# A change to a kernel

A Trainium2 kernel in Tile. Each change is traced through the code before it is run; then its result is given, and at the end why.

## The inputs

From the reference program:

~~~python
D_MODEL = 1024
BATCH = 1
SEQ = 1024
DEPTH = 1
CTX_LEN = 256
GRID_W = 64
EPS = 1e-6
N_MOD = 6
A_WIDTH = D_MODEL
A_GROUPS = 8
A_GROUP_DIM = A_WIDTH // A_GROUPS
A_CHUNK = 128
B_HEADS = 4
B_DK = D_MODEL // 2 // B_HEADS
B_DV = D_MODEL // B_HEADS
B_QK_WIDTH = B_HEADS * B_DK
B_V_WIDTH = B_HEADS * B_DV
GATE_RANK = 16
GATE_TEMP = 16.0
GLA_CHUNK = 64
D_FF = ((8 * D_MODEL // 3 + 255) // 256) * 256
IN_SIZES = (A_WIDTH, A_WIDTH, B_QK_WIDTH, B_QK_WIDTH, B_V_WIDTH, B_V_WIDTH,
            GATE_RANK, GATE_RANK, D_MODEL, D_MODEL)
kernel_name = "hybrid_gmlp_gla_diffusion_block"
_first_inputs = setup_inputs
_narrow_inputs = setup_inputs
~~~

The reference program's inputs, by name, type and shape:

~~~text
x: float32 [1, 1024, 1024]
c: float32 [1, 1024]
ctx: float32 [1, 256, 1024]
c_ctx: float32 [1024]
w_ada: float32 [1, 1024, 6144]
b_ada: float32 [1, 6144]
norm1_g: float32 [1, 1024]
w_in: float32 [1, 1024, 7200]
ln_v_g: float32 [1, 1024]
ln_v_b: float32 [1, 1024]
w_spatial: float32 [1, 8, 128, 128]
b_spatial: float32 [1, 8, 128]
w_alpha_f: float32 [1, 16, 512]
b_alpha_f: float32 [1, 512]
w_alpha_b: float32 [1, 16, 512]
b_alpha_b: float32 [1, 512]
gla_norm_g: float32 [1, 1024]
w_branch_a: float32 [1, 1024, 1024]
w_branch_b: float32 [1, 1024, 1024]
w_out: float32 [1, 1024, 1024]
norm2_g: float32 [1, 1024]
w_ffn_in: float32 [1, 1024, 5632]
w_ffn_out: float32 [1, 2816, 1024]
final_norm_g: float32 [1024]
~~~

## The kernel

This version passes the check below. Parts that the changes do not touch are left out, as marked.

~~~python
from contextlib import ExitStack
import concourse.bass as bass
import concourse.tile as tile
from concourse import mybir
from concourse.masks import make_identity
from concourse._compat import with_exitstack
F32 = mybir.dt.float32
F32R = mybir.dt.float32r
U32 = mybir.dt.uint32
AF = mybir.ActivationFunctionType
ALU = mybir.AluOpType
AX = mybir.AxisListType
PSUM = bass.MemoryType.PSUM
P = 128
T = 1024
TC = 256
D = 1024
KT = D // P
NT = T // P
NTC = TC // P
HEADS = 4
DV = 256
EPS = 1e-6
C_U, C_V, C_Q, C_K, C_VV, C_R, C_AF, C_GA, C_GB = 0, 1024, 2048, 2560, 3072, 4096, 5120, 5152, 6176
DFF = 2816
NF = DFF // P
@with_exitstack
def block_kernel(
    ctx: ExitStack,
    tc: tile.TileContext,
    x,
    c,
    ctx_in,
    c_ctx,
    w_ada,
    b_ada,
    norm1_g,
# ... lines 38 to 52 left out
    w_ffn_out,
    final_norm_g,
    out,
):
# ... lines 57 to 61 left out
    cst = ctx.enter_context(tc.tile_pool(name="cst", bufs=1))
    slots = ctx.enter_context(tc.tile_pool(name="slots", bufs=40))
    wraw = ctx.enter_context(tc.tile_pool(name="wraw", bufs=3))
    wspl = ctx.enter_context(tc.tile_pool(name="wspl", bufs=4))
    scope = ctx.enter_context(ExitStack())
    small = scope.enter_context(tc.tile_pool(name="small", bufs=2))
    dram = ctx.enter_context(tc.tile_pool(name="dram", bufs=1, space=bass.MemoryType.DRAM))
    psm = ctx.enter_context(tc.tile_pool(name="psm", bufs=4, space=PSUM))
    psg = ctx.enter_context(tc.tile_pool(name="psg", bufs=4, space=PSUM))
    uid = [0]
    def nm(s):
        uid[0] += 1
        return f"{s}_{uid[0]}"
    def slot(shape, dt=F32):
        return slots.tile(shape, dt, tag="s", name=nm("s"))
    def bank(shape=(P, 512)):
        return psm.tile(list(shape), F32, tag="m", name=nm("m"))
    def gbank(shape=(P, 512)):
        return psg.tile(list(shape), F32, tag="g", name=nm("g"))
    def f(ap):
        return ap.bitcast(F32)
    ident = cst.tile([P, P], F32, name="ident")
    make_identity(nc, ident)
    prow_c = cst.tile([16, P], F32, name="prow_c")
    nc.sync.dma_start(prow_c[0:8, :], c[0].rearrange("(k p) -> k p", p=P))
    nc.sync.dma_start(prow_c[8:16, :], c_ctx.rearrange("(k p) -> k p", p=P))
    prow = cst.tile([48, P], F32, name="prow")
# ... lines 89 to 94 left out
    for n2 in range(2):
        nc.gpsimd.dma_start(brow[n2], b_ada[0:1, n2 * 1024:(n2 + 1) * 1024])
    sel = cst.tile([1, 4], F32, name="sel")
    nc.vector.memset(sel[:, 0:2], 1.0)
    nc.vector.memset(sel[:, 2:4], 0.0)
    ones = cst.tile([P, P], F32, name="ones")
    nc.vector.memset(ones, 1.0)
    nhalf = cst.tile([P, 8], F32, name="nhalf")
    nc.vector.memset(nhalf, -0.5)
    mtmp = slot([P, 2, P])
    mask_up = cst.tile([P, P], U32, name="mask_up")
    mask_lo = cst.tile([P, P], U32, name="mask_lo")
    nc.gpsimd.affine_select(out=mtmp[:, 0, :], in_=ones, pattern=[[1, P]], compare_op=ALU.is_ge, fill=0.0, base=0, channel_multiplier=-1)
    nc.gpsimd.affine_select(out=mtmp[:, 1, :], in_=ones, pattern=[[-1, P]], compare_op=ALU.is_ge, fill=0.0, base=0, channel_multiplier=1)
    nc.vector.tensor_copy(mask_up, mtmp[:, 0, :])
    nc.vector.tensor_copy(mask_lo, mtmp[:, 1, :])
    gab = slot([P, KT, 32])
    nc.gpsimd.dma_start(gab, w_in[:, C_AF:C_AF + 32].rearrange("(k p) f -> p k f", p=P))
    wg = slot([P, 512])
    nc.gpsimd.memset(wg, 0.0)
    for d, wa in enumerate((w_alpha_f[0], w_alpha_b[0])):
        for q in range(3):
            nc.gpsimd.dma_start(wg[64 * d + 16 * q:64 * d + 16 * q + 16, :], wa)
    wsc = slot([P, 2, 512], F32R)
    wgt, scanm = wsc[:, 0, :], wsc[:, 1, :]
    sm = slot([P, 512])
    nc.gpsimd.memset(sm, 1.0)
    nc.gpsimd.memset(sm.rearrange("p (c t) -> p c t", t=64)[:, :, 0:1], 0.0)
    nc.gpsimd.tensor_copy(scanm, sm)
    attzt = slot([P, 2, 512])
    nc.gpsimd.memset(attzt, 0.0)
    attz = [attzt[:, i, :] for i in range(2)]
    ptp = gbank()
    nc.tensor.transpose(ptp[:, :16], prow_c, ident[:16, :16])
    cs = cst.tile([P, KT, 2], F32, name="cs")
# ... lines 130 to 133 left out
    cs4 = cst.tile([P, KT, 4], F32R, name="cs4")
    nc.vector.tensor_copy(cs4[:, :, 0:2], cs)
    nc.vector.tensor_sub(cs4[:, :, 2:4], cs, f(cs4[:, :, 0:2]))
    pcol = cst.tile([P, 48], F32, name="pcol")
    n1c, n2c, lngc, lnbc, glac = (pcol[:, 8 * i:8 * i + 8] for i in range(5))
    bac = (pcol[:, 40:44], pcol[:, 44:48])
    def rstd_of(ss, n, width):
        r = small.tile([P, 8], F32, tag="rstd", name=nm("rstd"), bufs=6)
        nc.vector.tensor_scalar(r[:, :n], ss, 1.0 / width, EPS, op0=ALU.mult, op1=ALU.add)
        nc.gpsimd.tensor_tensor(r[:, :n], r[:, :n], nhalf[:, :n], op=ALU.pow)
        return r
    def rms_scaled(xt, dst=None):
        if dst is None:
            dst = slot([P, D])
        ss = small.tile([P, 1], F32, tag="ss", name=nm("ss"), bufs=4)
        nc.scalar.activation(dst, xt, AF.Square, accum_out=ss)
        r = rstd_of(ss, 1, D)
        nc.vector.tensor_scalar(dst, xt, r[:, 0:1], None, op0=ALU.mult)
        return dst
    def modulate_T(xn_tiles, ks, dst, scale, shift, flip):
        n = P * len(xn_tiles)
        pt = gbank()
        for i, k in enumerate(ks):
            for j, xt in enumerate(xn_tiles):
                nc.tensor.transpose(pt[:, i * n + j * P:i * n + (j + 1) * P], xt[:, k * P:(k + 1) * P], ident)
        for i, k in enumerate(ks):
            src, hi_ap, lo_ap = pt[:, i * n:(i + 1) * n], dst(0, k), dst(1, k)
            raw = small.tile([P, 512], F32, tag="raw", name=nm("raw"), bufs=4)
            nc.scalar.activation(hi_ap, src, AF.Identity, bias=shift(k), scale=scale(k))
            nc.vector.tensor_scalar(raw[:, :n], src, scale(k), shift(k), op0=ALU.mult, op1=ALU.add)
            (nc.gpsimd if flip(k) else nc.vector).tensor_sub(lo_ap, raw[:, :n], f(hi_ap))
    class Fm:
        def __init__(self, halves=2):
            self.t = [[[] for _ in range(KT // 2)] for _ in range(2)]
            for _ in range(halves):
                self.more()
        def more(self):
            for part in range(2):
                for k in range(KT // 2):
                    self.t[part][k].append(slot([P, 2, 512], F32R))
        def get(self, part, k, t0, n):
            h, o = divmod(t0, 512)
            return self.t[part][k // 2][h][:, k % 2, o:o + n]
    def normed(xs, fm_get, scale, shift):
        for t0 in range(0, len(xs), 4):
            grp = xs[t0:t0 + 4]
            w = P * len(grp)
            each = 512 // w
            for k in range(0, KT, each):
                modulate_T(grp, range(k, k + each), lambda part, k: fm_get(part, k, t0 * P, w), scale, shift, lambda k: k % 2 == 1)
    hc = [[slot([P, 4, TC], F32R) for _ in range(2)] for _ in range(2)]
    def hc_get(part, k, t0, n):
        return hc[part][k // 4][:, k % 4, t0:t0 + n]
    lo_sub = [None]
    def split_w(raw, shape, pool=None):
        if pool is None:
            hi = wspl.tile(shape, F32R, tag="w", name=nm("whi"))
            lo = wspl.tile(shape, F32R, tag="w", name=nm("wlo"))
        else:
            hi, lo = slot(shape, F32R), slot(shape, F32R)
        nc.scalar.copy(hi, raw)
        lo_sub[0] = nc.vector.tensor_sub(lo, raw, f(hi)).ins
        return hi, lo
    def raw_w(shape):
        return wraw.tile(shape, F32, tag="r", name=nm("wr"))
    first = [None]
    def load_in_order(dst, src):
        if first[0] is None:
            first[0] = nc.sync.dma_start(dst, src).ins
        else:
            with tc.issue_after(first[0]):
                first[0] = nc.sync.dma_start(dst, src).ins
    nload = [0]
    def load_w(dst, src):
        nload[0] += 1
        if nload[0] <= 3:
            load_in_order(dst, src)
        else:
            with tc.issue_after(first[0]):
                nc.sync.dma_start(dst, src)
    def load_fm(w, c0):
        raw = raw_w([P, KT, P])
        load_w(raw, w[:, c0:c0 + P].rearrange("(k p) f -> p k f", p=P))
        return split_w(raw, [P, KT, P])
    PASS = ((0, 0), (0, 1), (1, 0))
    def mm_fm(ps, ws, get, t0, n, nk=KT):
        for k in range(nk):
            for i, (a, b) in enumerate(PASS):
                nc.tensor.matmul(ps, ws[a][:, k, :], get(b, k, t0, n), start=k == 0 and i == 0, stop=k == nk - 1 and i == 2)
    def tm_unit(w, c0, get, nt, evac):
        banks = [bank((P, 2, 256)) for _ in range(nt // 2)]
        for kh in range(2):
            raw = raw_w([P, 4, 256])
            load_w(raw, w[kh * 512:(kh + 1) * 512, c0:c0 + 256].rearrange("(k p) f -> p k f", p=P))
            ws = split_w(raw, [P, 4, 256])
            for tp, ps in enumerate(banks):
                for j in range(2):
                    for k in range(4):
                        for i, (a, b) in enumerate(PASS):
                            nc.tensor.matmul(
                                ps[:, j, :], get(b, 4 * kh + k, (2 * tp + j) * P, P), ws[a][:, k, :],
                                start=kh == 0 and j == 0 and k == 0 and i == 0, stop=kh == 1 and k == 3 and i == 2, skip_group_check=True,
                            )
                if kh == 1:
                    evac(ps, tp)
    def fm_unit(w, c0, get, evac, halves=(0, 1)):
        ws = load_fm(w, c0)
        for h in halves:
            ps = bank()
            mm_fm(ps, ws, get, h * 512, 512)
            evac(ps, h)
        return ws
    def rows_of(src, n):
        tiles = []
        for t in range(n):
            xt = slot([P, D])
            load_in_order(xt, src[t * P:(t + 1) * P, :])
            tiles.append(xt)
        return tiles
    pada = [bank((4, 512)) for _ in range(4)]
    for n2 in range(2):
        for h in range(2):
            nc.tensor.matmul(pada[2 * n2 + h], sel, brow[n2][:, h * 512:(h + 1) * 512], start=True, stop=False)
    graw = raw_w([P, KT, P])
    nc.vector.memset(graw, 0.0)
    for k in range(KT):
        for n2 in range(2):
            w = slot([P, 1024])
            load_in_order(w, w_ada[k * P:(k + 1) * P, n2 * 1024:(n2 + 1) * 1024])
            ws = split_w(w, [P, 1024], pool=True)
            for h in range(2):
                for a in range(2):
# ... lines 266 to 278 left out
    def aft_evac(dst, ps):
        nc.scalar.copy(dst, ps)
        for d in range(2):
            sl = slice(64 * d + 32, 64 * d + 64)
            nc.vector.tensor_sub(dst[sl], ps[sl], f(dst[sl]))
# ... lines 284 to 293 left out
    sh1 = cst.tile([P, 8, 2], F32, name="sh1")
    s1 = cst.tile([P, 8, 2], F32, name="s1")
# ... lines 296 to 302 left out
    msk = small.tile([P, 2, 2], F32, tag="msk", name="msk", bufs=1)
# ... lines 304 to 313 left out
    ps = bank()
# ... lines 315 to 321 left out
        ps = bank()
        mm_fm(ps[:, :TC], ws, hc_get, 0, TC)
        nc.scalar.copy(kc[:, h, :], ps[:, :TC])
        def evac(ps, tp, h=h):
            if h == 0:
                xl.extend(rows_of(x, NT))
                xl[:4] = [rms_scaled(t) for t in xl[:4]]
            for j in range(2):
                nc.scalar.copy(vc[j][:, h, :], ps[:, j, :])
# ... lines 331 to 336 left out
    def log_gates(d, pieces):
# ... lines 338 to 352 left out
        lt = small.tile([P, T // 64], F32, tag="lt", name=nm("lt"), bufs=4)
        nc.vector.tensor_copy(lt, e.rearrange("p (c t) -> p c t", t=64)[:, :, 63 if d == 0 else 0])
        return e, gt, lt
    def gates(d, pieces):
        e, gt, lt = log_gates(d, pieces)
        e4 = e.rearrange("p (s c t) -> p s c t", c=2, t=64)[:, :, d, :]
        l2 = lt.rearrange("p (s c) -> p s c", c=2)[:, :, d]
        nc.vector.tensor_sub(e4, e4, l2.unsqueeze(2).to_broadcast([P, NT, 64]))
        nc.scalar.activation(gt, e, AF.Exp, scale=1.0 / 16)
        nc.scalar.activation(e, e, AF.Exp, scale=-1.0 / 16)
        return lt, gt, e
    def kv_products(kmat, sls, vs):
        ptr = gbank()
        kt = small.tile([P, 2, P], F32, tag="kt", name=nm("kt"), bufs=2)
        for j, sl in enumerate(sls):
            nc.tensor.transpose(ptr[:, j * P:(j + 1) * P], kmat[:, sl], ident)
        nc.scalar.copy(kt[:, :len(sls), :], ptr[:, :P * len(sls)])
        pkv = gbank((P, 2, DV))
        for j, vt in enumerate(vs):
            nc.tensor.matmul(pkv[:, j, :], kt[:, j, :], vt, start=j == 0, stop=True, skip_group_check=True)
        return pkv
    def seq(n):
        return slice(n * P, (n + 1) * P)
    aft = slot([P, T], F32R)
    for h in range(2):
        ps = bank()
# ... lines 379 to 381 left out
    def gate_b(h):
        for fo in (2 * h, 2 * h + 1):
            def evac(ps, hf, fo=fo):
                sl = slice(hf * 512, (hf + 1) * 512)
                sr = small.tile([P, 512], F32, tag="raw", name=nm("sr"), bufs=4)
                nc.scalar.activation(sr, ps, AF.Silu)
                nc.vector.tensor_mul(braw[fo][:, sl], braw[fo][:, sl], sr)
            fm_unit(w_in, C_R + fo * P, hT.get, evac)
    def head_gates(h):
        eqs, eks, dec = [], [], []
        for d in range(2):
            lt, eq, ek = gates(d, [(h, aft[:, o:o + 512], o) for o in (0, 512)])
            eqs.append(eq)
            eks.append(ek)
            dc = small.tile([P, NT], F32, tag="dec", name=nm("dec"), bufs=4)
            nc.vector.tensor_add(dc[:, :NT - 1], lt[:, 1:2 * NT - 2:2], lt[:, 2:2 * NT:2])
            nc.vector.tensor_copy(dc[:, NT - 1:NT], lt[:, 0:1] if d == 0 else lt[:, 2 * NT - 1:2 * NT])
            nc.scalar.activation(dc, dc, AF.Exp, scale=1.0 / 16)
            dec.append(dc)
        return eqs, eks, dec
    def head_products(h, eqs, eks):
        def times(es, scale):
            def evac(ps, hf):
                for e in es:
                    sl = e[:, hf * 512:(hf + 1) * 512]
                    nc.vector.scalar_tensor_tensor(sl, ps, scale, sl, op0=ALU.mult, op1=ALU.mult)
            return evac
        v = [slot([P, 4, DV]) for _ in range(2)]
        tm_unit(w_in, C_VV + h * DV, hT.get, NT, lambda ps, tp: nc.scalar.copy(v[tp // 2][:, 2 * (tp % 2):2 * (tp % 2) + 2, :], ps))
        fm_unit(w_in, C_K + h * P, hT.get, times(eks, 1.0))
        fm_unit(w_in, C_Q + h * P, hT.get, times(eqs, float(P) ** -0.5))
        return v
    def head(h, qq, kk, dec, v, between):
        def vt(n):
            return v[n // 4][:, n % 4, :]
        last = [None]
        def in_order(emit):
            if last[0] is None:
                last[0] = emit().ins
            else:
                with tc.issue_after(last[0]):
                    last[0] = emit().ins
        store = [[slot([P, 4, DV]) for _ in range(2)] for _ in range(2)]
        def mst(d, n):
            return store[d][n // 4][:, n % 4, :]
# ... lines 427 to 432 left out
        def keys_T(d, ns):
            ptr = gbank()
            kt = small.tile([P, 2, P], F32, tag="kt", name=nm("kt"), bufs=2)
            def emit():
                for j, n in enumerate(ns):
                    r = nc.tensor.transpose(ptr[:, j * P:(j + 1) * P], kk[d][:, seq(n)], ident)
                return r
            in_order(emit)
            nc.scalar.copy(kt[:, :len(ns), :], ptr[:, :P * len(ns)])
            return kt
        def advance(d, ns, kt):
            pkv = gbank((P, 2, DV))
            def emit():
                for j, n in enumerate(ns):
                    r = nc.tensor.matmul(pkv[:, j, :], kt[:, j, :], vt(n), start=j == 0, stop=True, skip_group_check=True)
                return r
            in_order(emit)
            for j, n in enumerate(ns):
                n2 = n + 1 - 2 * d
                t = small.tile([P, DV], F32, tag="nst", name=nm("nst"), bufs=3)
                nc.vector.tensor_add(t, pkv[:, j, :], mst(d, n))
                nc.vector.tensor_scalar(mst(d, n2), t, dec[d][:, min(n, n2):min(n, n2) + 1], None, op0=ALU.mult)
        kts = []
        for i in range(len(groups) + 1):
            if i < len(groups):
                kts.append(keys_T(*groups[i]))
            if i >= 1:
                advance(*groups[i - 1], kts[i - 1])
        between()
        rb = [slot([P, T]) for _ in range(2)]
        def scores(hf):
            for d, mask in ((0, mask_up), (1, mask_lo)):
                pa = gbank((P, 4, P))
                def emit():
                    for j in range(4):
                        sl = seq(4 * hf + j)
                        r = nc.tensor.matmul(pa[:, j, :], kk[d][:, sl], qq[d][:, sl], start=j == 0, stop=True, skip_group_check=True)
                    return r
                in_order(emit)
                nc.vector.copy_predicated(
                    out=attz[d].rearrange("p (s i) -> p s i", i=P), mask=mask.unsqueeze(1).to_broadcast([P, 4, P]), data=pa
                )
            att = small.tile([P, 4, P], F32, tag="raw", name=nm("att"), bufs=4)
            nc.vector.tensor_add(att.rearrange("p s i -> p (s i)"), attz[0], attz[1])
            return att
        def outputs(jp, att):
            po = gbank((P, 2, DV))
            def emit():
                for j in range(2):
                    n = 2 * jp + j
                    nc.tensor.matmul(po[:, j, :], qq[1][:, seq(n)], mst(1, n), start=j == 0, stop=False, skip_group_check=True)
                    nc.tensor.matmul(po[:, j, :], qq[0][:, seq(n)], mst(0, n), start=False, stop=False, skip_group_check=True)
                for j in range(2):
                    n = 2 * jp + j
                    r = nc.tensor.matmul(po[:, j, :], att[:, n % 4, :], vt(n), start=False, stop=True, skip_group_check=True)
                return r
            in_order(emit)
            on = small.tile([P, 2, DV], F32, tag="raw", name=nm("on"), bufs=4)
            ss = small.tile([P, 2], F32, tag="ss2", name=nm("ss2"))
# ... lines 492 to 497 left out
        def outputs_T(jp, on):
            pt = gbank((P, 2, DV))
            def emit():
                for fo in range(2):
                    for j in range(2):
                        r = nc.tensor.transpose(pt[:, fo, j * P:(j + 1) * P], on[:, j, fo * P:(fo + 1) * P], ident)
                return r
            in_order(emit)
            for fo in range(2):
                nc.vector.tensor_scalar(rb[fo][:, 2 * jp * P:2 * (jp + 1) * P], pt[:, fo, :], glac[:, 2 * h + fo:2 * h + fo + 1], None, op0=ALU.mult)
        atts = [scores(0), scores(1)]
        ons = []
        for jp in range(5):
            if jp < 4:
                ons.append(outputs(jp, atts[jp // 2]))
            if jp >= 1:
                outputs_T(jp - 1, ons[jp - 1])
# ... lines 515 to 517 left out
    for d in range(2):
        ek, _, lt = log_gates(d, [(h, aftc, h * TC) for h in range(HEADS)])
        left = small.tile([P, 2 * NT], F32, tag="left", name=nm("left"), bufs=1)
# ... lines 521 to 523 left out
        ek3 = ek.rearrange("p (c t) -> p c t", t=64)
        nc.vector.tensor_sub(ek3, left.unsqueeze(2).to_broadcast([P, 2 * NT, 64]), ek3)
        nc.scalar.activation(ek, ek, AF.Exp, scale=1.0 / 16)
        nc.vector.tensor_mul(ek, ek, kc.rearrange("p h t -> p (h t)"))
        dc = small.tile([P, HEADS], F32, tag="dcc", name=nm("dcc"))
        nc.scalar.activation(dc, t2[:, :, d].rearrange("p (h n) -> p h n", n=NTC)[:, :, 1 - d], AF.Exp, scale=1.0 / 16)
        order = (0, 1) if d == 0 else (1, 0)
        for h in range(HEADS):
            pkv = kv_products(ek, [seq(2 * h + n) for n in order], [vc[n][:, h, :] for n in order])
            m = small.tile([P, DV], F32, tag="nst", name=nm("nst"), bufs=3)
# ... lines 534 to 536 left out
    for h in range(HEADS):
        now, ahead = ahead, None
        def between():
            global_next.append(head_gates(h + 1) if h + 1 < HEADS else None)
        global_next = []
        head(h, *now, v, between)
        ahead = global_next[0]
        if ahead:
            v = head_products(h + 1, *ahead[:2])
    def split_act(raw):
        hi, lo = slot([P, T], F32R), slot([P, T], F32R)
        nc.scalar.copy(hi, raw)
        nc.vector.tensor_sub(lo, raw, f(hi))
        return hi, lo
    bs = []
# ... lines 552 to 554 left out
    def act_get(lst):
        return lambda part, k, t0, n: lst[k][part][:, t0:t0 + n]
    def ada_cols(chunk, dst):
        acc = slot([P, D])
        nc.vector.memset(acc, 0.0)
        nc.gpsimd.dma_start(acc[0:1, :], b_ada[0:1, chunk * D:(chunk + 1) * D])
        for k in range(KT):
            w = raw_w([P, D])
# ... lines 563 to 565 left out
        for hf in range(2):
            pb = gbank((P, 4, P))
            nc.tensor.matmul(pb, ones, acc[:, hf * 512:(hf + 1) * 512], start=True, stop=True)
            t = small.tile([P, 4, P], F32, tag="raw", name=nm("adat"), bufs=4)
            nc.vector.tensor_mul(t, pb, ident.unsqueeze(1).to_broadcast([P, 4, P]))
            nc.vector.tensor_reduce(dst[:, 4 * hf:4 * hf + 4], t, axis=AX.X, op=ALU.add)
    def row_of(col):
        row = slot([P, D])
        for hf in range(2):
            pb = gbank((P, 4, P))
            for j in range(4):
                k = 4 * hf + j
                nc.tensor.matmul(pb[:, j, :], col[:, k:k + 1].to_broadcast([P, P]), ident, start=j == 0, stop=True, skip_group_check=True)
            nc.vector.tensor_copy(row[:, hf * 512:(hf + 1) * 512], pb.rearrange("p j i -> p (j i)"))
        return row
    mods = [cst.tile([P, 8], F32, name=f"mod{i}") for i in range(4)]
    ada = (step for i in range(4) for step in ada_cols(2 + i, mods[i]))
    y = []
    for fo in range(KT):
        sg = slot([P, T])
        fm_unit(w_in, C_GB + fo * P, hT.get, lambda ps, hf: nc.scalar.activation(sg[:, hf * 512:(hf + 1) * 512], ps, AF.Sigmoid))
        [next(ada, None) for _ in range(3 if fo else 0)]
        def evac(ps, hf):
            sl = slice(hf * 512, (hf + 1) * 512)
            nc.vector.tensor_mul(sg[:, sl], ps, sg[:, sl])
        fm_unit(w_branch_b, fo * P, act_get(bs), evac)
        [next(ada, None) for _ in range(2)]
        y.append(sg)
    next(ada, None)
    g1, sh2, s2, g2 = mods
    nc.vector.tensor_scalar(s2, s2, 1.0, None, op0=ALU.add)
    nc.vector.tensor_mul(s2, s2, n2c)
# ... lines 598 to 600 left out
    for hf in range(2):
        pt = gbank((P, 4, P))
        for j in range(4):
            nc.tensor.transpose(pt[:, j, :], wsp[:, 4 * hf + j, :], ident)
        nc.scalar.copy(wspT[:, 4 * hf:4 * hf + 4, :], pt)
    bsp = slot([P, 8, P])
    nc.gpsimd.dma_start(bsp.rearrange("p g q -> p (g q)"), b_spatial[0].rearrange("g q -> (g q)").partition_broadcast(P))
    for hf in range(2):
        pb = gbank((P, 4, P))
        nc.tensor.matmul(pb, ones, wspT[:, 4 * hf:4 * hf + 4, :], start=True, stop=True)
        for j in range(4):
            g = 4 * hf + j
            nc.vector.scalar_tensor_tensor(bsp[:, g, :], pb[:, j, :], lnbc[:, g:g + 1], bsp[:, g, :], op0=ALU.mult, op1=ALU.add)
    KH = NF // 2
    lh, rh = slice(0, 512), slice(512, 1024)
    wsum = [{n: dram.tile([P, 512], F32, name=f"ws{n}{k}", tag=f"ws{n}{k}") for n in ("T1", "T2", "T3", "T4")} for k in range(KH)]
    def weight_sums():
        for k in range(KH):
            top, low = slot([P, D]), slot([P, D])
            nc.sync.dma_start(top, w_ffn_out[k * P:(k + 1) * P, :])
            nc.sync.dma_start(low, w_ffn_out[(k + KH) * P:(k + KH + 1) * P, :])
            b11, b12, b21, b22 = top[:, lh], top[:, rh], low[:, lh], low[:, rh]
            nc.vector.tensor_sub(b12, b22, b12)
            nc.vector.tensor_add(b11, b12, b11)
# ... lines 625 to 631 left out
    stats = small.tile([P, NT, 4, 6], F32, tag="bst", name="bst", bufs=1)
    for gp in range(4):
        def evac(ps, tp):
            t = vg[gp][tp // 2][:, 2 * (tp % 2):2 * (tp % 2) + 2, :]
            nc.scalar.activation(t, ps, AF.Gelu)
            for j in range(2):
                nc.vector.bn_stats(stats[:, 2 * tp + j, gp, :], t[:, j, :])
        [next(wsums, None) for _ in range(3)]
        tm_unit(w_in, C_V + gp * 256, hT.get, NT, evac)
    mv = small.tile([P, NT, 2], F32, tag="mv", name="mv", bufs=1)
    for tt in range(NT):
        nc.vector.bn_aggr(mv[:, tt, :], stats[:, tt])
    r = rstd_of(mv[:, :, 1], NT, 1.0)
    shift = small.tile([P, NT], F32, tag="shift", name="shift", bufs=1)
    nc.vector.scalar_tensor_tensor(shift, mv[:, :, 0], -1.0, r, op0=ALU.mult, op1=ALU.mult)
    for gp in range(4):
        for tt in range(NT):
            t = vg[gp][tt // 4][:, tt % 4, :]
            if tt % 2:
                nc.scalar.activation(t, t, AF.Identity, bias=shift[:, tt:tt + 1], scale=r[:, tt:tt + 1])
            else:
                nc.vector.tensor_scalar(t, t, mv[:, tt, 0:1], r[:, tt:tt + 1], op0=ALU.subtract, op1=ALU.mult)
    as_ = [None] * KT
    late = {}
    for g in range(8):
        halves = []
        def evac(ps, hf):
            u = small.tile([P, 512], F32, tag="raw", name=nm("u"), bufs=4)
            nc.scalar.activation(u, ps, AF.Gelu)
            halves.append(u)
        fm_unit(w_in, C_U + g * P, hT.get, evac)
        if g < 4:
            as_[g] = slot([P, T], F32R), slot([P, T], F32R)
        elif g < 7:
            late[g] = slot([P, T])
        for hf in range(2):
            pm = gbank((P, 4, P))
            for j in range(4):
                nc.tensor.matmul(
                    pm[:, j, :], vg[g // 2][hf][:, j, (g % 2) * P:(g % 2) * P + P], wspT[:, g, :], start=j == 0, stop=True, skip_group_check=True
                )
            mx = small.tile([P, 4, P], F32, tag="raw", name=nm("mx"), bufs=4)
            nc.vector.scalar_tensor_tensor(mx, pm, lngc[:, g:g + 1], bsp[:, g, :].unsqueeze(1).to_broadcast([P, 4, P]), op0=ALU.mult, op1=ALU.add)
            mx = mx.rearrange("p s i -> p (s i)")
            sl = slice(hf * 512, (hf + 1) * 512)
            a = late[g][:, sl] if g in late else mx
            nc.vector.tensor_mul(a, halves[hf], mx)
            halves[hf] = a
        if g == 7:
            for i, u in late.items():
                as_[i] = split_act(u)
            as_[g] = slot([P, T], F32R), slot([P, T], F32R)
        if g not in late:
            for hf, a in enumerate(halves):
                hi, lo = (t[:, hf * 512:(hf + 1) * 512] for t in as_[g])
                nc.scalar.copy(hi, a)
                nc.vector.tensor_sub(lo, a, f(hi))
    def gate_a(fo):
        sg = []
        def evac(ps, hf):
            sg.append(small.tile([P, 512], F32, tag="raw", name=nm("sg"), bufs=4))
            nc.scalar.activation(sg[hf], ps, AF.Sigmoid)
        fm_unit(w_in, C_GA + fo * P, hT.get, evac)
        return sg
    def out_weights(n):
        cols = slice(n * 512, (n + 1) * 512)
        parts = []
        for kp in range(KT // 2):
            raw = raw_w([P, 2, 512])
            nc.sync.dma_start(raw, w_out[kp * 256:(kp + 1) * 256, cols].rearrange("(k p) f -> p k f", p=P))
            (nc.vector if kp % 2 else nc.gpsimd).tensor_mul(raw, raw, g1r[:, cols].unsqueeze(1).to_broadcast([P, 2, 512]))
            parts.append(split_w(raw, [P, 2, 512], pool=True))
        return parts
    nxt = gate_a(0)
    for fo in range(KT):
        sg, nxt = nxt, gate_a(fo + 1) if fo + 1 < KT else None
        if fo + 2 == KT:
            g1r = row_of(g1)
        def evac(ps, hf):
            sl = slice(hf * 512, (hf + 1) * 512)
            nc.vector.tensor_mul(sg[hf], ps, sg[hf])
            nc.vector.tensor_add(y[fo][:, sl], y[fo][:, sl], sg[hf])
        fm_unit(w_branch_a, fo * P, act_get(as_), evac)
        if fo + 2 == KT:
            wo = out_weights(0)
    yF = Fm()
    for hf in range(2):
        for k in range(KT):
            hi, lo = (yF.get(part, k, hf * 512, 512) for part in range(2))
            nc.scalar.copy(hi, y[k][:, hf * 512:(hf + 1) * 512])
            nc.vector.tensor_sub(lo, y[k][:, hf * 512:(hf + 1) * 512], f(hi))
    def pe(ins):
        return tc.keep_in_program_order(ins)
    x2d = [dram.tile([P, D], F32, name=f"x2d{tt}", tag=f"x2d{tt}") for tt in range(NT)]
    x2, xns = [], []
    def project(n, tt, wo):
        cols = slice(n * 512, (n + 1) * 512)
        if n == 0:
            xt = slot([P, D])
            nc.sync.dma_start(xt, x[tt * P:(tt + 1) * P, :])
            x2.append(xt)
        xt = x2[tt]
        ps = bank()
        for k in range(KT):
            for i, (a, b) in enumerate(PASS):
                pe(nc.tensor.matmul(ps, yF.get(b, k, tt * P, P), wo[k // 2][a][:, k % 2, :], start=k == 0 and i == 0, stop=k == KT - 1 and i == 2))
        nc.vector.tensor_add(xt[:, cols], xt[:, cols], ps)
        if n == 1:
            xn = slot([P, D])
            rms_scaled(xt, xn)
            xns.append(xn)
            nc.sync.dma_start(x2d[tt], xt)
    blk = [[None, None], [None, None]]
    def block_T(t, get_bank):
        for j in range(2):
            blk[j][t] = [slot([P, 2, 512]) for _ in range(2)]
        for k in range(KT):
            pt = get_bank()
            for i in range(4):
                pe(nc.tensor.transpose(pt[:, i * P:(i + 1) * P], xns[4 * t + i][:, k * P:(k + 1) * P], ident))
            dst = blk[k // 4][t][(k % 4) // 2][:, k % 2, :]
            if k % 2:
                nc.vector.tensor_scalar(dst, pt, s2[:, k:k + 1], sh2[:, k:k + 1], op0=ALU.mult, op1=ALU.add)
            else:
                nc.scalar.activation(dst, pt, AF.Identity, bias=sh2[:, k:k + 1], scale=s2[:, k:k + 1])
    def parts_of(raw, shape=(P, 2, 512)):
        hi, lo = slot(list(shape), F32R), slot(list(shape), F32R)
        nc.scalar.copy(hi, raw)
        nc.vector.tensor_sub(lo, raw, f(hi))
        return hi, lo
    def combined(op, xs, ys, eng):
        out = []
        for i, (a, b) in enumerate(zip(xs, ys)):
            o = slot([P, 2, 512])
            getattr(eng[i], op)(o, a, b)
            out.append(o)
        return out
    def moving(tiles):
        return [parts_of(t) for t in tiles]
    for tt in range(NT):
        project(0, tt, wo)
    wo = out_weights(1)
    for tt in range(6):
        project(1, tt, wo)
    block_T(0, gbank)
    op_t = {}
    op_t["B11"], op_t["B21"] = moving(blk[0][0]), moving(blk[1][0])
# ... lines 779 to 781 left out
    small = ctx.enter_context(tc.tile_pool(name="small2", bufs=2, reuse_waits="tile"))
    def weights(fi, which=(0, 1)):
        got = []
        for i in which:
            w = raw_w([P, KT, P])
            nc.sync.dma_start(w, w_ffn_in[:, i * DFF + fi * P:i * DFF + (fi + 1) * P].rearrange("(k p) f -> p k f", p=P))
            got.append(w)
        return got
    def weights_a(va):
        hi, lo = split_w(va, [P, KT, P])
        return {"A11": (hi[:, 0:4, :], lo[:, 0:4, :]), "A12": (hi[:, 4:8, :], lo[:, 4:8, :])}
    def weights_s(va, ga, ops, eng):
        a11, a12, a21, a22 = va[:, 0:4, :], va[:, 4:8, :], ga[:, 0:4, :], ga[:, 4:8, :]
        s32, s14 = slot([P, 2, 4, P]), slot([P, 2, 4, P])
        nc.vector.tensor_sub(s32[:, 0], a11, a21)
        nc.vector.tensor_sub(s32[:, 1], a22, s32[:, 0])
        eng.tensor_add(s14[:, 0], s32[:, 1], a11)
        eng.tensor_sub(s14[:, 1], a12, s32[:, 1])
        hi, lo = parts_of(s32, (P, 2, 4, P))
        ops["S3"], ops["S2"] = ((hi[:, i], lo[:, i]) for i in range(2))
        hi, lo = parts_of(s14, (P, 2, 4, P))
        ops["S1"], ops["S4"] = ((hi[:, i], lo[:, i]) for i in range(2))
        both = slot([P, 2, 4, P], F32R)
        nc.scalar.copy(both[:, 0], a22)
        nc.vector.tensor_sub(both[:, 1], a22, f(both[:, 0]))
        ops["A22"] = both[:, 0], both[:, 1]
    def product(ps, wts, mov, start):
        for k in range(4):
            for i, (a, b) in enumerate(PASS):
                pe(nc.tensor.matmul(ps, wts[a][:, k, :], mov[k // 2][b][:, k % 2, :], start=start and k == 0 and i == 0, stop=k == 3 and i == 2, skip_group_check=True))
    actd = [dram.tile([P, T], F32, name=f"actd{fi}", tag=f"actd{fi}") for fi in range(NF)]
    def tmp(s):
        return small.tile([P, 512], F32, tag="ev", name=nm(s), bufs=6)
    def first(q):
        q["A"] = gbank()
        product(q["A"], q["ops"]["A11"], op_t["B11"], True)
        q["p1"] = tmp("p1")
        nc.scalar.copy(q["p1"], q["A"])
    def second(q):
        product(q["A"], q["ops"]["A12"], op_t["B21"], False)
    def rest(q, fi, mid=None):
        ops, p1 = q["ops"], q["p1"]
        X, Y, q7, u3 = bank(), bank(), tmp("q7"), tmp("u3")
        product(X, ops["S3"], op_t["T3"], True)
        nc.scalar.copy(q7, X)
        if mid:
            mid()
        product(X, ops["S2"], op_t["T2"], False)
        nc.vector.tensor_add(u3, X, p1)
        nc.gpsimd.tensor_sub(q7, u3, q7)
        product(Y, ops["S1"], op_t["T1"], True)
        nc.vector.tensor_add(u3, Y, u3)
        nc.scalar.activation(u3, u3, AF.Silu)
        product(X, ops["A22"], op_t["T4"], False)
        nc.vector.tensor_add(p1, X, p1)
        nc.scalar.activation(p1, p1, AF.Silu)
        nc.vector.tensor_mul(p1, p1, q["A"])
        nc.sync.dma_start(actd[fi][:, 0:512], p1)
        product(Y, ops["S4"], op_t["B22"], False)
        nc.vector.tensor_add(q7, Y, q7)
        nc.vector.tensor_mul(q7, q7, u3)
        nc.sync.dma_start(actd[fi][:, 512:1024], q7)
    EARLY = 4
    quads = []
    for fi in range(0, EARLY, 2):
        pair = [{"ops": weights_a(*weights(fi + i, (0,)))} for i in range(2)]
        for q in pair:
            first(q)
        if fi == 0:
            block_T(1, bank)
        for q in pair:
            second(q)
        quads += pair
    b11, b21, b12, b22 = blk[0][0], blk[1][0], blk[0][1], blk[1][1]
    dve = (nc.vector, nc.vector)
    t3 = combined("tensor_sub", b22, b12, dve)
    op_t["T3"] = moving(t3)
    t2 = combined("tensor_add", t3, b11, dve)
    op_t["T2"] = moving(t2)
    weights_s(*weights(0), quads[0]["ops"], nc.vector)
    op_t["T1"] = moving(combined("tensor_sub", b12, b11, dve))
    op_t["T4"] = moving(combined("tensor_sub", b21, t2, dve))
    op_t["B22"] = moving(b22)
    for fi in range(NF):
        if fi < EARLY:
            if fi:
                weights_s(*weights(fi), quads[fi]["ops"], nc.vector)
            rest(quads[fi], fi)
        else:
            va, ga = weights(fi)
            q = {"ops": weights_a(va)}
            weights_s(va, ga, q["ops"], nc.gpsimd)
            first(q)
            rest(q, fi, lambda: second(q))
    g2r = row_of(g2)
    sk = [slot([P, 2, 512]) for _ in range(KH // 2 + 1)]
    def act_q(k, t):
        return actd[k][:, rh if t else lh]
    def w_q(k, n):
        return w_ffn_out[k * P:(k + 1) * P, rh if n else lh]
    nraw = [0]
    def raw_tile(*srcs):
        nraw[0] += 1
        t = raw_w([P, 2, 512]) if nraw[0] % 2 else wspl.tile([P, 2, 512], F32, tag="w", name=nm("wr2"))
        for i, src in enumerate(srcs):
            nc.sync.dma_start(t[:, i, :], src)
        return t
    def operands(name, k):
        k2 = k + KH
        s = sk[k // 2][:, k % 2, :]
        if name == "P1":
            return raw_tile(act_q(k, 0), w_q(k, 0))
        if name == "P2":
            return raw_tile(act_q(k2, 0), w_q(k2, 0))
        if name == "P7":
            t, r = raw_tile(act_q(k, 0), wsum[k]["T3"]), tmp("a21")
            nc.sync.dma_start(r, act_q(k, 1))
            nc.vector.tensor_sub(t[:, 0, :], t[:, 0, :], r)
            nc.scalar.copy(s, t[:, 0, :])
        elif name == "P6":
            t = raw_tile(act_q(k2, 1), wsum[k]["T2"])
            nc.vector.tensor_sub(t[:, 0, :], t[:, 0, :], s)
            nc.scalar.copy(s, t[:, 0, :])
        elif name == "P5":
            t = raw_tile(act_q(k, 0), wsum[k]["T1"])
            nc.vector.tensor_add(t[:, 0, :], t[:, 0, :], s)
        elif name == "P4":
            t = raw_tile(act_q(k2, 1), wsum[k]["T4"])
        else:
            t = raw_tile(act_q(k2, 0), w_q(k2, 1))
            nc.vector.tensor_sub(t[:, 0, :], t[:, 0, :], s)
        return t
    def prepared(name):
        t = operands(name, 0)
        for k in range(KH):
            t, now = operands(name, k + 1) if k + 1 < KH else None, t
            yield parts_of(now)
    def quarter(name, banks, start):
        for k, o in enumerate(prepared(name)):
            for tt in range(4):
                for i, (a, b) in enumerate(PASS):
                    pe(nc.tensor.matmul(banks[tt], o[b][:, 0, tt * P:(tt + 1) * P], o[a][:, 1, :], start=start and k == 0 and i == 0, stop=k == KH - 1 and i == 2, skip_group_check=True))
    def four():
        t = [slot([P, 2, 512]) for _ in range(2)]
        return [t[i // 2][:, i % 2, :] for i in range(4)]
    A, X = [gbank() for _ in range(4)], [bank() for _ in range(4)]
    quarter("P1", A, True)
    p1 = four()
    for tt in range(4):
        nc.scalar.copy(p1[tt], A[tt])
    quarter("P7", X, True)
    q7 = four()
    for tt in range(4):
        nc.scalar.copy(q7[tt], X[tt])
    quarter("P2", A, False)
    fin = []
    fng, junkt = slot([P, D]), slot([P, 2, 512])
    junk = junkt[:, 0, :]
    nc.gpsimd.dma_start(fng, final_norm_g.partition_broadcast(P))
    def residual(tt):
        xt = slot([P, D])
        nc.sync.dma_start(xt, x2d[tt])
        fin.append(xt)
    def join(xt, sl, src):
        t = tmp("gj")
        nc.vector.tensor_mul(t, src, g2r[:, sl])
        nc.vector.tensor_add(xt[:, sl], xt[:, sl], t)
    for tt in range(4):
        residual(tt)
        join(fin[tt], lh, A[tt])
    quarter("P6", X, False)
    u3 = four()
    for tt in range(4):
        nc.vector.tensor_add(u3[tt], X[tt], p1[tt])
        nc.vector.tensor_sub(q7[tt], u3[tt], q7[tt])
        nc.vector.tensor_mul(q7[tt], q7[tt], g2r[:, rh])
        nc.vector.tensor_add(fin[tt][:, rh], fin[tt][:, rh], q7[tt])
    Y = [gbank() for _ in range(4)]
    quarter("P5", Y, True)
    def finish(tt):
        xt = fin[tt]
        ss = small.tile([P, 2], F32, tag="ss", name=nm("ss"), bufs=4)
        for i, sl in enumerate((lh, rh) if tt < 4 else (rh, lh)):
            nc.scalar.activation(junk, xt[:, sl], AF.Square, accum_out=ss[:, i:i + 1])
        nc.vector.tensor_add(ss[:, 0:1], ss[:, 0:1], ss[:, 1:2])
        r = rstd_of(ss[:, 0:1], 1, D)
        for sl in (lh, rh):
            nc.vector.scalar_tensor_tensor(xt[:, sl], xt[:, sl], r[:, 0:1], fng[:, sl], op0=ALU.mult, op1=ALU.mult)
            nc.sync.dma_start(out[tt * P:(tt + 1) * P, sl], xt[:, sl])
    for tt in range(4):
        residual(4 + tt)
        nc.vector.tensor_add(u3[tt], Y[tt], u3[tt])
        join(fin[4 + tt], rh, u3[tt])
    quarter("P4", X, False)
    for tt in range(4):
        nc.vector.tensor_add(p1[tt], X[tt], p1[tt])
        join(fin[4 + tt], lh, p1[tt])
        finish(4 + tt)
    o = list(prepared("P3"))
    for tt in range(4):
        for k in range(KH):
            for i, (a, b) in enumerate(PASS):
                pe(nc.tensor.matmul(Y[tt], o[k][b][:, 0, tt * P:(tt + 1) * P], o[k][a][:, 1, :], start=False, stop=k == KH - 1 and i == 2, skip_group_check=True))
        join(fin[tt], rh, Y[tt])
        finish(tt)
_INS = [
    "x", "c", "ctx", "c_ctx", "w_ada", "b_ada", "norm1_g", "w_in", "ln_v_g", "ln_v_b", "w_spatial", "b_spatial",
    "w_alpha_f", "b_alpha_f", "w_alpha_b", "b_alpha_b", "gla_norm_g", "w_branch_a", "w_branch_b", "w_out",
    "norm2_g", "w_ffn_in", "w_ffn_out", "final_norm_g",
]
_OUTS = [((1, 1024, 1024), "float32")]
def kernel(**inputs):
    import numpy as _np
    import concourse.bacc as _bacc
    import concourse.tile as _tile
    from concourse import mybir as _mybir
    from concourse.bass_utils import run_bass_kernel_spmd as _run
    nc = _bacc.Bacc("TRN2", target_bir_lowering=False, num_devices=1)
    arrays, args = {}, []
    for name in _INS:
        a = _np.ascontiguousarray(inputs[name])
        arrays[f"in_{name}_dram"] = a
        args.append(nc.dram_tensor(f"in_{name}_dram", a.shape, _mybir.dt.from_np(a.dtype), kind="ExternalInput").ap())
    for i, (shape, dtype) in enumerate(_OUTS):
        dt = _mybir.dt.from_np(_np.dtype(dtype))
        args.append(nc.dram_tensor(f"out_{i}_dram", shape, dt, kind="ExternalOutput").ap())
    with _tile.TileContext(nc) as tc:
        block_kernel(tc, *args)
    r = _run(nc, [arrays], core_ids=[0])
    got = tuple(r.results[0][f"out_{i}_dram"] for i in range(len(_OUTS)))
    return got[0]
~~~

## The check

Each version is built for the chip and then run in the instruction-level simulator with its race detector on. The run must end, and the outputs must be finite and agree with the reference within bounds. A version can fail by a data race, a semaphore race, a deadlock, NaN or inf, wrong values, a read of memory that it has not written, or a refusal by the build. The simulator fills memory that was never written with NaN and refuses most reads of bytes that still belong to an earlier tile. Tile gives a tile its slot at its first write; tiles of one tag take their slots in the order in which the code first writes them, while other ready work may be reordered; a deadlock over slots is found when the kernel is built. The race detector takes semaphore waits and drains, with what follows from them, as order. Queue order serves between TensorE's matmuls and transposes, except in the row-tile case below; on another engine it does not order a compute instruction's write after an earlier compute instruction's read, whatever the distance. It also counts as data races, when nothing orders them, two engines on one PSUM bank and 32-partition quadrant, reads included; two matmuls from different row tiles of one tiling mode into one bank and quadrant; and two Pool instructions in which different Q7 cores both read or both write the same 16 partitions, the cores being counted from each operand's start partition. A wait on an engine's compute instruction covers its earlier compute instructions. Most reads of SBUF or PSUM bytes last written under another tensor's name are refused, padding included.

## Change 1, to the kernel above

~~~diff
--- before.py
+++ after.py
@@ -1,3 +1,4 @@
+import itertools
 from contextlib import ExitStack
 import concourse.bass as bass
 import concourse.tile as tile
@@ -699,7 +700,6 @@
         for kp in range(KT // 2):
             raw = raw_w([P, 2, 512])
             nc.sync.dma_start(raw, w_out[kp * 256:(kp + 1) * 256, cols].rearrange("(k p) f -> p k f", p=P))
-            (nc.vector if kp % 2 else nc.gpsimd).tensor_mul(raw, raw, g1r[:, cols].unsqueeze(1).to_broadcast([P, 2, 512]))
             parts.append(split_w(raw, [P, 2, 512], pool=True))
         return parts
     nxt = gate_a(0)
@@ -735,7 +735,9 @@
         for k in range(KT):
             for i, (a, b) in enumerate(PASS):
                 pe(nc.tensor.matmul(ps, yF.get(b, k, tt * P, P), wo[k // 2][a][:, k % 2, :], start=k == 0 and i == 0, stop=k == KT - 1 and i == 2))
-        nc.vector.tensor_add(xt[:, cols], xt[:, cols], ps)
+        t = small.tile([P, 512], F32, tag="raw", name=nm("g1p"), bufs=4)
+        nc.vector.tensor_mul(t, ps, g1r[:, cols])
+        nc.vector.tensor_add(xt[:, cols], xt[:, cols], t)
         if n == 1:
             xn = slot([P, D])
             rms_scaled(xt, xn)
@@ -862,18 +864,6 @@
     op_t["T1"] = moving(combined("tensor_sub", b12, b11, dve))
     op_t["T4"] = moving(combined("tensor_sub", b21, t2, dve))
     op_t["B22"] = moving(b22)
-    for fi in range(NF):
-        if fi < EARLY:
-            if fi:
-                weights_s(*weights(fi), quads[fi]["ops"], nc.vector)
-            rest(quads[fi], fi)
-        else:
-            va, ga = weights(fi)
-            q = {"ops": weights_a(va)}
-            weights_s(va, ga, q["ops"], nc.gpsimd)
-            first(q)
-            rest(q, fi, lambda: second(q))
-    g2r = row_of(g2)
     sk = [slot([P, 2, 512]) for _ in range(KH // 2 + 1)]
     def act_q(k, t):
         return actd[k][:, rh if t else lh]
@@ -916,48 +906,43 @@
         for k in range(KH):
             t, now = operands(name, k + 1) if k + 1 < KH else None, t
             yield parts_of(now)
-    def quarter(name, banks, start):
-        for k, o in enumerate(prepared(name)):
+    gen, early = prepared("P1"), []
+    for fi in range(NF):
+        if fi < EARLY:
+            if fi:
+                weights_s(*weights(fi), quads[fi]["ops"], nc.vector)
+            rest(quads[fi], fi)
+        else:
+            va, ga = weights(fi)
+            q = {"ops": weights_a(va)}
+            weights_s(va, ga, q["ops"], nc.gpsimd)
+            first(q)
+            rest(q, fi, lambda: second(q))
+            if fi == NF - 2:
+                early = [next(gen)]
+    def quarter(gen, banks, start, side=(), per=2):
+        side = list(side)
+        for k, o in enumerate(gen):
             for tt in range(4):
                 for i, (a, b) in enumerate(PASS):
                     pe(nc.tensor.matmul(banks[tt], o[b][:, 0, tt * P:(tt + 1) * P], o[a][:, 1, :], start=start and k == 0 and i == 0, stop=k == KH - 1 and i == 2, skip_group_check=True))
+            if k >= 1:
+                for _ in range(per):
+                    if side:
+                        side.pop(0)()
+        for s in side:
+            s()
     def four():
         t = [slot([P, 2, 512]) for _ in range(2)]
         return [t[i // 2][:, i % 2, :] for i in range(4)]
-    A, X = [gbank() for _ in range(4)], [bank() for _ in range(4)]
-    quarter("P1", A, True)
-    p1 = four()
-    for tt in range(4):
-        nc.scalar.copy(p1[tt], A[tt])
-    quarter("P7", X, True)
-    q7 = four()
-    for tt in range(4):
-        nc.scalar.copy(q7[tt], X[tt])
-    quarter("P2", A, False)
-    fin = []
-    fng, junkt = slot([P, D]), slot([P, 2, 512])
-    junk = junkt[:, 0, :]
-    nc.gpsimd.dma_start(fng, final_norm_g.partition_broadcast(P))
     def residual(tt):
         xt = slot([P, D])
         nc.sync.dma_start(xt, x2d[tt])
-        fin.append(xt)
+        return xt
     def join(xt, sl, src):
         t = tmp("gj")
         nc.vector.tensor_mul(t, src, g2r[:, sl])
         nc.vector.tensor_add(xt[:, sl], xt[:, sl], t)
-    for tt in range(4):
-        residual(tt)
-        join(fin[tt], lh, A[tt])
-    quarter("P6", X, False)
-    u3 = four()
-    for tt in range(4):
-        nc.vector.tensor_add(u3[tt], X[tt], p1[tt])
-        nc.vector.tensor_sub(q7[tt], u3[tt], q7[tt])
-        nc.vector.tensor_mul(q7[tt], q7[tt], g2r[:, rh])
-        nc.vector.tensor_add(fin[tt][:, rh], fin[tt][:, rh], q7[tt])
-    Y = [gbank() for _ in range(4)]
-    quarter("P5", Y, True)
     def finish(tt):
         xt = fin[tt]
         ss = small.tile([P, 2], F32, tag="ss", name=nm("ss"), bufs=4)
@@ -968,16 +953,46 @@
         for sl in (lh, rh):
             nc.vector.scalar_tensor_tensor(xt[:, sl], xt[:, sl], r[:, 0:1], fng[:, sl], op0=ALU.mult, op1=ALU.mult)
             nc.sync.dma_start(out[tt * P:(tt + 1) * P, sl], xt[:, sl])
-    for tt in range(4):
-        residual(4 + tt)
+    fin, got = {}, {}
+    def later(fn, *tiles):
+        return [lambda tt=tt: fn(tt) for tt in range(4)]
+    A, X = [gbank() for _ in range(4)], [bank() for _ in range(4)]
+    quarter(itertools.chain(early, gen), A, True)
+    g2r = row_of(g2)
+    p1 = four()
+    quarter(prepared("P7"), X, True, later(lambda tt: nc.scalar.copy(p1[tt], A[tt])), 1)
+    q7 = four()
+    quarter(prepared("P2"), A, False, later(lambda tt: nc.scalar.copy(q7[tt], X[tt])), 1)
+    fng, junkt = slot([P, D]), slot([P, 2, 512])
+    junk = junkt[:, 0, :]
+    nc.gpsimd.dma_start(fng, final_norm_g.partition_broadcast(P))
+    def c11(tt):
+        fin[tt] = residual(tt)
+        join(fin[tt], lh, A[tt])
+    quarter(prepared("P6"), X, False, later(c11), 1)
+    u3 = four()
+    Y = [gbank() for _ in range(4)]
+    def u3_of(tt):
+        nc.vector.tensor_add(u3[tt], X[tt], p1[tt])
+    def u2_of(tt):
+        nc.vector.tensor_sub(q7[tt], u3[tt], q7[tt])
+        join(fin[tt], rh, q7[tt])
+    quarter(prepared("P5"), Y, True, later(u3_of) + later(u2_of), 1)
+    def c22(tt):
+        fin[4 + tt] = residual(4 + tt)
         nc.vector.tensor_add(u3[tt], Y[tt], u3[tt])
         join(fin[4 + tt], rh, u3[tt])
-    quarter("P4", X, False)
-    for tt in range(4):
+    quarter(prepared("P4"), X, False, later(c22), 1)
+    def c21(tt):
         nc.vector.tensor_add(p1[tt], X[tt], p1[tt])
         join(fin[4 + tt], lh, p1[tt])
         finish(4 + tt)
-    o = list(prepared("P3"))
+    side = later(c21)
+    o = []
+    for k, parts in enumerate(prepared("P3")):
+        o.append(parts)
+        if k >= 2 and side:
+            side.pop(0)()
     for tt in range(4):
         for k in range(KH):
             for i, (a, b) in enumerate(PASS):
~~~

### Trace

**Step 1. The hunks in order.**
- `import itertools`.
- `out_weights` loses the multiply of `raw` by `g1r`. The wraw, wspl and slots tags stay.
- `project` gains `t` (small, tag "raw", bufs 4), a multiply of PSUM bank `ps` by `g1r[:, cols]`, and an add of `t` into `xt`.
- The FFN loop and `g2r = row_of(g2)` leave their place, so `sk`, `act_q`, `w_q`, `raw_tile`, `operands` and `prepared` now precede the loop.
- The loop returns after `gen, early = prepared("P1"), []`, with `early = [next(gen)]` after fi = 20. `quarter` takes a generator and a list of side callables.
- `residual` returns its tile. The straight-line quarter sequence goes.
- The new sequence has `A` (tag "g") and `X` (tag "m"), quarter P1, then `g2r = row_of(g2)`, then P7, P2, P6, P5 and P4 with side work, then P3 with `c21` as side work.

**Step 2. Is the g1 scaling still the same value?** Before, column n of `w_out` was scaled by g1[n] before the product. Now `nc.vector.tensor_mul(t, ps, g1r[:, cols])` scales column n of the product. `row_of` multiplies a broadcast column by `ident`, giving col[n] on every partition, so the two agree up to rounding. Shapes are [128, 512] on all sides. One input is PSUM and the other SBUF, and the PSUM page lets VectorE take one tensor input from PSUM. Legal and equal.

**Step 3. Who writes `g1r` first, and does `small` exist?** `g1r = row_of(g1)` runs at fo = 6, before `out_weights(0)` and every `project`. `small` in `project` is the first pool, since `small = ctx.enter_context(... "small2" ...)` is a later line. The lines between (779 to 781) are left out; they hold the remaining `project` calls, or else `block_T(1, bank)` would lack `xns[6]` and `xns[7]`. `rms_scaled` inside `project` already drew on `small`. Tag "raw" has 4 slots of 2 KiB; each `t` is read once by the next add.

**Step 4. Does the longer life of `g1r` overfill the 40 slots?**
- In project(1, 0): yF 16, wo 8, x2 8, xn 1, g1r 1, so 34.
- After project(1, 5), yF's first-half tiles (tokens 0 to 511) are done, leaving 8. Then `block_T(0, gbank)`: yF 8, wo 8, g1r 1, x2 2, xns 6, blk 4, so 29.
- With B11 and B21: yF 8, wo 8, g1r 1, x2 2, xns 2, blk 4, op_t 8, so 33.

Room remains.

**Step 5. `early` after fi = 20.** `next(gen)` calls `operands("P1", 0)` and `operands("P1", 1)`, reading `actd[0][:, 0:512]` and `actd[1][:, 0:512]`, stored by `nc.sync.dma_start(actd[fi][:, 0:512], p1)` at fi = 0 and 1. These are DRAM tiles that Tile tracks. With `nraw` = 1 the first goes to wraw, and with 2 the second to wspl. `parts_of` takes 2 slots.

In fi = 21, wspl holds the prefetched tile plus hi and lo, 3 of 4. wraw holds `va` and `ga`, 2 of 3, because the first raw tile ended in `parts_of`. For slots, op_t is 7 × 4 = 28, `weights_s` takes 1 + 1 + 2 + 2 + 1 = 7, and early takes 2, so 37 of 40. The `sk` tiles take a slot only when P7 writes them. `itertools.chain(early, gen)` gives k = 0 and then 1 to 10, so P1's `start` and `stop` indices are right. This part holds.

**Step 6. PSUM tag "g" across the new sequence.** The pool is `psg = ... bufs=4, space=PSUM`, and `gbank` always uses `tag="g"`. In order of first write:
- The last loop trip (fi = 21) writes `q["A"]`. Its last read is `nc.vector.tensor_mul(p1, p1, q["A"])`, so the bank is returned.
- `A, X = [gbank() for _ in range(4)], ...`; quarter P1 writes A[0] with tt = 0, k = 0, then A[1], A[2] and A[3]. All four g slots are taken.
- `g2r = row_of(g2)`: inside, for hf = 0, `pb = gbank((P, 4, P))`, whose first write is `nc.tensor.matmul(pb[:, j, :], ...)` with j = 0. This is the fifth live tile of tag "g".

Does any A bank come free before that write? A's accessors after P1 are:
- `nc.scalar.copy(p1[tt], A[tt])`, as side work of P7;
- `quarter(prepared("P2"), A, False, ...)`, which accumulates on A;
- `join(fin[tt], lh, A[tt])` in `c11`, as side work of P6, the last read.

A release waits for all of a tile's accessors, so each A slot is held until its `join`.

**Step 7. Could that join run before `pb` is written, by reordering?** `join` has `nc.vector.tensor_mul(t, src, g2r[:, sl])`, with `src` = A[tt]. `g2r` is the row that `row_of` fills by `nc.vector.tensor_copy(row[:, hf * 512:(hf + 1) * 512], pb...)`; with `sl = lh` that is the hf = 0 half, copied from the first `pb`. So the chain is:
- first `pb` needs a g slot;
- a g slot needs the last access of some A[tt];
- that access reads `g2r[:, lh]`;
- `g2r[:, lh]` needs the first `pb`.

This closes on itself. Nor can `pb` take its slot ahead of A[3]: tiles of one tag are first written in code order, and all four A banks are first written in P1, before `row_of` in the code. The removed arrangement had `g2r = row_of(g2)` ahead of the line that makes `A`, so its two `pb` tiles came and went before the four banks were taken. Reordering gives no way out, because the cycle consists of data and slot dependencies and involves no timing.

**Step 8. The remaining places.** `X` uses tag "m", 4 of 4, with no other bank asked for until the end. `Y` takes 4 g banks after `c11`, which would be in order if A were released. `fin` is keyed by tt: c11 fills 0 to 3 and c22 fills 4 to 7 before `c21` reads them. `u2_of` joins `rh` with `q7`, as the removed multiply and add did. P6's `operands` updates `sk` as before. Each `side` list is used up inside `quarter`'s loop over k, one call per k from k = 1, with nothing left for the trailing `for s in side: s()`, and in P3's loop the four `c21` calls go out at k = 2 to 5. No earlier Python error shows: `g2r` is bound before any `join` is called.

**Step 9. Weighing.** The g1 move, the prefetch and the side lists all close. One fault remains, and it is certain on every schedule: `row_of(g2)` asks for a fifth tile of a four-slot PSUM tag while all four tiles wait on its own result. Slot allocation happens as the kernel is built, so the cycle should be met there, before any simulated access. The forecast is a deadlock over the slots of tag "g".

Verdict before the run: it deadlocks (chance of passing: 3 in 100).

### Result

The version deadlocked.

~~~text
DeadlockException: Deadlock detected!
Tile wr_1810_12171 (needed by I-12172, InstDMACopy from kernel.py::877) is waiting for a slot of tag 'r' of pool 'wraw' (bufs=3); all of that tag's slots are held by wr_1786_12029, wr_1794_12076, wr_1802_12124.
Tile wr2_1814_12194 (needed by I-12195, InstDMACopy from kernel.py::877) is waiting for a slot of tag 'w' of pool 'wspl' (bufs=4); all of that tag's slots are held by wr2_1784_12022, wr2_1790_12052, wr2_1798_12100, wr2_1806_12148.
Tile g_1780_12008 (needed by I-12009, InstMatmult from kernel.py::579) is waiting for a slot of tag 'g' of pool 'psg' (bufs=4); all of that tag's slots are held by g_1742_11800, g_1743_11801, g_1744_11802, g_1745_11803.
If the tiles on a line above must be live at the same time, raise bufs= for their tag or give some of them another tag.
  line 1023, in kernel: with _tile.TileContext(nc) as tc:
~~~

## Trying a fix

Steps 6 and 7 found it: `g_1780` is the first `pb` of `row_of(g2)`, and `g_1742` to `g_1745` are the four `A` banks. The 'r' and 'w' lines are P7's raw tiles, queued behind it. Both `pb` tiles must precede `A`.

~~~diff
--- before.py
+++ after.py
@@ -957,7 +957,7 @@
     def later(fn, *tiles):
         return [lambda tt=tt: fn(tt) for tt in range(4)]
+    g2r = row_of(g2)
     A, X = [gbank() for _ in range(4)], [bank() for _ in range(4)]
     quarter(itertools.chain(early, gen), A, True)
-    g2r = row_of(g2)
     p1 = four()
     quarter(prepared("P7"), X, True, later(lambda tt: nc.scalar.copy(p1[tt], A[tt])), 1)
~~~

The two `pb` banks are copied out and released before P1 first writes `A`; `Y` then follows `c11`. At fi = 21 the row raises the slot count from 37 to at most 38 of 40. In P3, 22 parts plus about 19 other slots briefly exceed 40, but `c21` frees `fin` and `p1` without needing a later slot. A race hidden by the deadlock is the remaining risk, and it looks small. Chance of passing: 88 in 100.

The patched version passed the check.

The run confirms that the order `row_of(g2)` first, `A` second, builds and passes; the patched version was not run on a chip. The patch cures the fault. It gives up only the change's place for the row behind P1; the g1 move, prefetch and side lists stay. The line before the patch, that both `pb` tiles must precede `A`, holds with `row_of` called whole, while they share its tag "g" and the last access of each `A` bank is a `join` that reads `g2r`. The forecast that both `pb` banks are released before P1 first writes `A` is not assured: `A[0]` may take a free slot while they are still held. What the order gives is that both are first written before `A` and that their copies need nothing from `A`. The forecast's total above 40 in P3 is too high: the last two parts are first written after the subtractions that read all six `sk` tiles, so 22 parts need not be held beside all 19 other slots. `Y`, the only later g request, needs no mending.

## Why change 1 failed

The deciding rule is Tile's: a tile of a full tag waits until an earlier tile's last access is done, and tiles of one tag are first written in code order. So a helper that needs a slot of a tag, here `row_of(g2)`, cannot stand in the code behind a group that fills all of that tag's slots, here `A`, when no tile of the group can be released without the helper's result.

Before the change, `g2r = row_of(g2)` stood ahead of the line that makes `A`; both `pb` tiles came and went before the four banks were taken.

On a chip. The build stops while the instructions are being ordered, so no program exists and nothing reaches a chip.

The trace in hindsight. Steps 6 and 7 decided the case and hold: the message shows the wait that they derived, and the patched version passes with the order they pointed to.

Step 5's reading of the prefetch fits the pass: the tile left in wspl is k = 1, and the wraw tile of k = 0 is free once the copy and the subtraction in `parts_of` have run.

Step 3 rested partly on left-out lines for `xns[6]` and `xns[7]`. The patched version keeps the g1 move, the prefetch and the side lists, which settles those doubts for the check.

To carry over. When a helper that takes a slot, in PSUM or in SBUF, is placed past the point where a group fills all slots of that tag, check whether some tile of the group can be released without the helper's result. If none can, the slots deadlock.
